# A change to a kernel

A Trainium2 kernel in Tile. Each change is traced through the code before it is run; then its result is given, and at the end why.

## The inputs

From the reference program:

~~~python
D_MODEL = 2048
BATCH = 1
SEQ = 256
DEPTH = 1
EPS = 1e-6
NEG = -1e30
Q_BLOCK = 128
MLA_HEADS = 8
MLA_Q_LORA = 512
MLA_KV_LORA = 256
MLA_NOPE = 128
MLA_ROPE = 64
MLA_V = 128
ROPE_THETA = 10000.0
NSA_HEADS = 16
NSA_GROUPS = 2
NSA_HPG = NSA_HEADS // NSA_GROUPS
NSA_DK = 64
CMP_LEN = 32
CMP_STRIDE = 16
CMP_HIDDEN = 128
SLC_LEN = 64
SLC_TOPK = 16
WINDOW = 512
FORCE_SCORE = 1e4
MIX_WIDTH = MLA_HEADS * MLA_V + NSA_HEADS * NSA_DK
IN_SIZES = (MLA_Q_LORA, MLA_KV_LORA, MLA_ROPE, NSA_HEADS * NSA_DK) + (NSA_GROUPS * NSA_DK,) * 6 + (3 * NSA_HEADS,)
IN_COLS = sum(IN_SIZES)
D_FF = -(-8 * D_MODEL // (3 * 256)) * 256
kernel_name = 'hybrid_mla_nsa_parallel_heads'
_drawn_inputs = setup_inputs
def setup_inputs(seed: int = 0) -> dict:
    key = jax.random.key(seed)
    ks = jax.random.split(key, 24)
    f32 = jnp.float32
    def nrm(k, shape, fan_in):
        return jax.random.normal(k, shape, f32) * (fan_in ** -0.5)
    def gain(k, shape):
        return 1.0 + 0.01 * jax.random.normal(k, shape, f32)
    L = DEPTH
    return {
        'x': jax.random.normal(ks[0], (BATCH, SEQ, D_MODEL), f32),
        'attn_norm_g': gain(ks[1], (L, D_MODEL)),
        'w_in': nrm(ks[2], (L, D_MODEL, IN_COLS), D_MODEL),
        'mla_q_norm_g': gain(ks[3], (L, MLA_Q_LORA)),
        'mla_kv_norm_g': gain(ks[4], (L, MLA_KV_LORA)),
        'w_uq': nrm(ks[5], (L, MLA_Q_LORA, MLA_HEADS * (MLA_NOPE + MLA_ROPE)), MLA_Q_LORA),
        'w_uk': nrm(ks[6], (L, MLA_KV_LORA, MLA_HEADS * MLA_NOPE), MLA_KV_LORA),
        'w_uv': nrm(ks[7], (L, MLA_KV_LORA, MLA_HEADS * MLA_V), MLA_KV_LORA),
        'cmp_pos_k': 0.1 * jax.random.normal(ks[8], (L, CMP_LEN, NSA_DK), f32),
        'cmp_pos_v': 0.1 * jax.random.normal(ks[9], (L, CMP_LEN, NSA_DK), f32),
        'w_cmp_k1': nrm(ks[10], (L, CMP_LEN * NSA_DK, CMP_HIDDEN), CMP_LEN * NSA_DK),
        'w_cmp_k2': nrm(ks[11], (L, CMP_HIDDEN, NSA_DK), CMP_HIDDEN),
        'w_cmp_v1': nrm(ks[12], (L, CMP_LEN * NSA_DK, CMP_HIDDEN), CMP_LEN * NSA_DK),
        'w_cmp_v2': nrm(ks[13], (L, CMP_HIDDEN, NSA_DK), CMP_HIDDEN),
        'w_o': nrm(ks[14], (L, MIX_WIDTH, D_MODEL), MIX_WIDTH),
        'ffn_norm_g': gain(ks[15], (L, D_MODEL)),
        'w_gate': nrm(ks[16], (L, D_MODEL, D_FF), D_MODEL),
        'w_up': nrm(ks[17], (L, D_MODEL, D_FF), D_MODEL),
        'w_down': nrm(ks[18], (L, D_FF, D_MODEL), D_FF),
        'final_norm_g': gain(ks[19], (D_MODEL,)),
    }
def setup_inputs(seed=0):
    import zlib
    import numpy as np
    out = dict(_drawn_inputs(seed))
    spreads = {}
    factors = {'attn_norm_g': 8.0,
     'mla_q_norm_g': 8.0,
     'mla_kv_norm_g': 8.0,
     'cmp_pos_k': 8.0,
     'ffn_norm_g': 30.265,
     'final_norm_g': 33.868,
     'cmp_pos_v': 8.0}
    for name, (base, spread) in spreads.items():
        noise = np.random.default_rng([zlib.crc32(name.encode()), seed]).standard_normal(out[name].shape)
        drawn = base * np.exp(spread * noise) if base else spread * noise
        out[name] = jnp.asarray(drawn.astype(out[name].dtype))
    for name, factor in factors.items():
        out[name] = (out[name] * factor).astype(out[name].dtype)
    return out
~~~

## The kernel

This version passes the check below. Parts that the changes do not touch are left out, as marked.

~~~python
from contextlib import ExitStack
import numpy as np
import concourse.bass as bass
import concourse.tile as tile
from concourse import mybir
from concourse._compat import with_exitstack
F32 = mybir.dt.float32
F32R = mybir.dt.float32r
BF16 = mybir.dt.bfloat16
AF = mybir.ActivationFunctionType
ALU = mybir.AluOpType
AX = mybir.AxisListType
P = 128
S = 256
D = 2048
KD = D // P
FF = 5632
NF = FF // P
NFH = NF // 2
EPS = 1e-6
NEG = -1e30
C_Q, C_KV, C_KR, C_NQ = 0, 512, 768, 832
C_KC, C_VC, C_KS, C_VS, C_KW, C_VW, C_G = 1856, 1984, 2112, 2240, 2368, 2496, 2624
G1W = 880
# ... lines 25 to 30 stand in the diff
        return [("w", k) for k in keys]
    def A(name, i):
        return [(name, i, 0), (name, i, 1)]
    s += [("rb0",)] + w(("q", 0, 0)) + [("gates",)] + w(("q", 0, 1), ("w1k", 0), ("q", 1, 0))
    s += [("rope_k",)] + w(("w1k", 1), ("q", 1, 1), ("w1v", 0), ("cq", 0, 0))
    s += [("ck",)] + w(("w1v", 1), ("cq", 0, 1))
    extra = [A("cq", 1), A("cq", 2), A("cq", 3), A("ckv", 0), A("ckv", 1), [("uk", 0)],
             [("uk", 1), ("uv", 0), ("uv", 1)], [("uq", 0), ("uq", 1), ("uq", 2)],
             [("woN", 0, 0), ("uq", 3), ("woN", 0, 1)]]
    after = {(0, 3): [("cv",)], (3, 0): [("ssq", "q")], (3, 3): [("rb", "q")],
             (5, 0): [("ssq", "kv")], (5, 1): [("rb", "kv")], (8, 0): [("rope", 0)], (8, 1): [("rope", 1)]}
    late = []
    for p in range(9):
        d = (A("q", p + 2) if p + 2 < 8 else []) + extra[p]
        if p < 8:
            s += [("qk", p, 0)]
        for i, k in enumerate(d):
# ... lines 48 to 58 left out
            s += after.get((p, i), [])
    s += [("mqk", 0)]
    extra = [[("woN", 0, 2), ("woN", 0, 3)]]
    for dg in range(1, 4):
        extra += [([("uq", 3 + dg)] if dg < 3 else []) + [("woN", dg, 0), ("woN", dg, 1)],
                  [("woN", dg, 2), ("woN", dg, 3)]]
    for m in range(1, 8):
        d = extra[m - 1]
        s += w(d[0]) + (late if m == 1 else []) + [("mqk", m), ("mt", m - 1)] + w(*d[1:]) + [("mpv", m - 1)]
    s += w(("woM", 0, 0)) + [("mt", 7)] + w(("woM", 0, 1)) + [("mpv", 7)] + w(("woM", 0, 2), ("woM", 0, 3))
    for dg in range(1, 4):
        s += w(("woM", dg, 0), ("woM", dg, 1)) + [("tp", dg - 1)] + w(("woM", dg, 2), ("woM", dg, 3))
    for h in range(2):
        for f in range(h * NFH, (h + 1) * NFH):
            if f == 0:
                s += w(("gate", 0, 0), ("up", 0, 0)) + [("tp", 3)] + w(("gate", 1, 0), ("up", 1, 0))
# ... lines 75 to 122 stand in the diff
                    nc.vector.tensor_sub(lo[:, c0:c2], raw[:, c0:c2], hi[:, c0:c2].bitcast(F32))
                    if c2 < c1:
# ... lines 125 to 135 stand in the diff
def layer_kernel(ctx: ExitStack, tc: tile.TileContext, a: dict, out: bass.AP):
    nc = tc.nc
    order = plan()
    i_w = [i for i, k in enumerate(order) if k[0] != "g1"][0]
    def wsrc(i):
# ... lines 141 to 147 stand in the diff
    cst1 = cp.tile([P, 544], F32, name="cst1")
    ident, maskf, w2 = cst1[:, 0:128], cst1[:, 128:256], cst1[:, 256:384]
    VM = cst1[:, 384:448].rearrange("p (t h c) -> p t h c", t=2, h=2)
    VV = cst1[:, 448:512].rearrange("p (t h c) -> p t h c", t=2, h=2)
    posk, posv = cst1[:, 512:528], cst1[:, 528:544]
    cst2 = cp.tile([P, 640], F32, name="cst2")
    perm, cosT, sinT = cst2[:, 0:128], cst2[:, 128:384], cst2[:, 384:640]
    dummy = cp.tile([P, 2], F32, name="dummy")
    half = cp.tile([P, 2], F32, name="half")
    ones = cp.tile([P, 1], F32, name="ones")
    x = cp.tile([P, 2, D], F32, name="x")
    RB = cp.tile([P, S], F32, name="RB")
    RBq = cp.tile([P, S], F32, name="RBq")
    RBkv = cp.tile([P, S], F32, name="RBkv")
# ... lines 162 to 168 stand in the diff
    nc.scalar.activation(dummy, half, AF.Exp)
    def rms_rstd(dst, ss, n):
        nc.vector.tensor_scalar(dst, ss, 1.0 / n, EPS, op0=ALU.mult, op1=ALU.add)
        nc.gpsimd.tensor_tensor(dst, dst, half, op=ALU.pow)
    def bcast_rows(dst, col, ps):
        for t in range(2):
            nc.tensor.transpose(ps[:, t * P:(t + 1) * P], col[:, t:t + 1].to_broadcast([P, P]), ident)
        nc.scalar.copy(dst, ps[:, 0:S])
    def mmA(ps, hi, lo, act, start, stop):
        nc.tensor.matmul(ps[0:hi.shape[1], :], hi, act, start=start, stop=False)
        nc.tensor.matmul(ps[0:hi.shape[1], 0:S], lo, act[:, 0, :], start=False, stop=stop)
    def mm3(ps, hi, lo, act, start, stop):
        nc.tensor.matmul(ps, hi, act[:, 0, :], start=start, stop=False)
        nc.tensor.matmul(ps, hi, act[:, 1, :], start=False, stop=False)
        nc.tensor.matmul(ps, lo, act[:, 0, :], start=False, stop=stop)
    ps = ctx.enter_context(tc.tile_pool(name="ps", bufs=1, space=bass.MemoryType.PSUM))
    def bank(tag, name):
        return ps.tile([P, 512], F32, tag=tag, name=name, bufs=2 if tag in ("ds", "PT") else 1)
    def bank2(name):
        return ps.tile([P, 2, 512], F32, tag="S1", name=name)
    ctx.enter_context(tc.manual_schedule(engines={mybir.EngineType.PE}))
    steps = iter(program())
# ... lines 191 to 196 stand in the diff
    def evac(pt, rb, name, rows=P, tag="u"):
        u = ap.tile([P, S], F32, tag=tag, name=f"u_{name}", bufs=2 if tag == "u" else 1)
        nc.vector.tensor_mul(u[:rows], pt[:rows, 0:S], rb[:rows])
        return u
    def evac2(pt, rb, name):
        u = ap.tile([P, 2, S], F32, tag="scr", name=f"u_{name}", bufs=3)
        nc.vector.tensor_mul(u, pt.rearrange("p (a c) -> p a c", a=2), rb[:, None, :].to_broadcast([P, 2, S]))
        return u
    hT = hp.tile([P, KD, 2, S], F32R, tag="big", name="hT")
    KS = [ap.tile([P, KSW], F32R, name=f"KS{g}") for g in range(2)]
    KA = [ap.tile([P, KSW], F32R, name=f"KA{g}") for g in range(2)]
    ps_k = [bank("ds", "ps_kc"), bank("ds", "ps_vc"), bank("S0", "ps_krg")]
    s1 = bank2("ps_kskw")
    ps_k += [s1[:, 0, :], s1[:, 1, :]]
    ps_v = [bank("PT", "ps_v0"), bank("PT", "ps_v1")]
    cols = [(0, 128), (128, 256), (256, 368), (368, 496), (496, 624)]
    def after(dst):
        nc.gpsimd.tensor_copy(dst, lo[:, 0:1].bitcast(F32))
    xcs = {}
    for k in range(KD):
        if k in (0, 1, 6, 10):
            c0 = (k + 3) // 4 * 4 if k < 6 else k + 2
            t = xcs[c0] = ap.tile([P, 4, S], F32, tag="xt", name=f"xt{c0}", bufs=2)
            if k == 0:
                nc.sync.dma_start(t[:, 0:1, :], a["xT"][:, 0:1, :])
                W._dma(1)
                nc.sync.dma_start(t[:, 1:4, :], a["xT"][:, 1:4, :])
            else:
                after(t[:, 0, 0:1])
                nc.sync.dma_start(t, a["xT"][:, c0:c0 + 4, :])
        xc = xcs[k - k % 4]
        if k == 3:
            after(cst1[:, 0:1])
            nc.sync.dma_start(cst1, a["c1"])
        if k in (5, 7, 9, 11):
            i = (k - 5) // 2
            t, xs = i // 2, slice(i % 2 * 1024, i % 2 * 1024 + 1024)
            after(x[:, t, xs.start:xs.start + 1])
            nc.sync.dma_start(x[:, t, xs], a["x"][:, t, xs])
        if k == 13:
            after(cst2[:, 0:1])
            nc.sync.dma_start(cst2, a["c2"])
        if k == 14:
            nc.vector.tensor_copy(identb, ident)
            nc.vector.tensor_copy(maskb, maskf[:, None, :].to_broadcast([P, 2, P]))
            for g in range(2):
                nc.gpsimd.dma_start(KA[g][64:70, :], a["augk"])
            for t in range(2):
                for i in range(4):
                    square_sum(t, i)
            nc.vector.tensor_reduce(ssq[:, 1, :, 0], ssq[:, 0, :, :], axis=AX.X, op=ALU.add)
            rms_rstd(rstd[:, 0, :], ssq[:, 1, :, 0], D)
        nc.scalar.activation(hT[:, k, 0, :], xc[:, k % 4, :], AF.Copy, scale=gcols[:, k:k + 1])
# ... lines 250 to 256 stand in the diff
        for t in range(2):
            h_, l_ = hT[:, k, 0, t * P:(t + 1) * P], hT[:, k, 1, t * P:(t + 1) * P]
            nc.tensor.matmul(ps_v[t][:, 0:S], h_, hi[:, 624:880], start=st, stop=False)
            nc.tensor.matmul(ps_v[t][:, 0:S], h_, lo[:, 624:880], start=False, stop=False)
            nc.tensor.matmul(ps_v[t][:, 0:S], l_, hi[:, 624:880], start=False, stop=sp)
    assert next(steps) == ("rb0",)
    bcast_rows(RB, rstd[:, 0, :], bank("O", "ps_rb"))
    kc = evac(ps_k[0], RB, "kc")
    vc = evac(ps_k[1], RB, "vc")
    krg = evac(ps_k[2], RB, "krg", rows=112, tag="krg")
    def blocks_of(src, pos, name):
        t = ap.tile([P, 768], F32, tag="e", name=f"bl_{name}", bufs=4)
        bl = t[:, 0:512].rearrange("p (j g c) -> p j g c", j=16, g=2)
        k2 = t[:, 512:768].rearrange("p (g m) -> p g m", g=2)
        nc.gpsimd.memset(t[:, 0:512], 0.0)
        for g in range(2):
            for l in range(2):
                nc.scalar.copy(k2[64 * l:64 * l + 64, g, :], src[64 * g:64 * g + 64, l:S:2])
        for g in range(2):
            for j in (0, 8):
                nc.gpsimd.tensor_tensor(bl[:, j:j + 8, g, 0:15],
                                        k2[:, g, j:j + 120].rearrange("p (c l) -> p l c", l=8),
                                        pos[:, j:j + 8, None].to_broadcast([P, 8, 15]), op=ALU.add)
        return bl
    def put_keys(u, off, name):
        khi = ap.tile([P, S], F32R, tag="scr", name=f"kh_{name}", bufs=3)
        nc.scalar.copy(khi, u)
        kv = [t.rearrange("p (a c) -> p a c", a=2)[:, :, off:off + P] for t in KS]
        ka = [t.rearrange("p (a c) -> p a c", a=2)[:, :, off:off + P] for t in KA]
        for g in range(2):
            r = slice(64 * g, 64 * g + 64)
# ... lines 288 to 290 left out
            nc.scalar.copy(kv[g][64:128], hv)
# ... lines 292 to 296 left out
    for t in range(2):
        vf = ap.tile([P, S], F32, tag="u", name=f"vf{t}", bufs=2)
        nc.vector.tensor_scalar(vf, ps_v[t][:, 0:S], rstd[:, 0, t:t + 1], None, op0=ALU.mult)
        vf4 = vf.rearrange("p (b c) -> p b c", b=4)
        nc.scalar.copy(V[:, t, :, 0, :], vf4)
        nc.vector.tensor_sub(V[:, t, :, 1, :], vf4, V[:, t, :, 0, :].bitcast(F32))
    def do_gates():
        gp = bank("S0", "ps_g")
        for t in range(2):
            nc.tensor.transpose(gp[:, t * P:t * P + 112], krg[0:112, t * P:(t + 1) * P], ident[0:112, 0:112])
        nc.scalar.activation(gates, gp[:, 0:S].rearrange("p (t c) -> p t c", t=2)[:, :, 64:112], AF.Exp, scale=-1.0)
        nc.vector.tensor_scalar(gates, gates, 1.0, None, op0=ALU.add)
# ... lines 309 to 316 left out
    st = {}
    def compress_hidden(which, j, w):
        if j == 0:
            st["h" + which] = bank("PT" if which == "k" else "O", f"ps_h{which}")
# ... lines 321 to 323 left out
        if j == 1:
# ... lines 325 to 327 left out
            nc.scalar.activation(e, hid, AF.Exp, scale=-1.0)
            nc.vector.tensor_scalar(e, e, 1.0, None, op0=ALU.add)
# ... lines 330 to 332 left out
    def compress_keys():
        o = st["hk"][:, 256:512]
        nc.tensor.matmul(o[0:64, 0:32], w2[:, 0:64], st["hsk"], start=True, stop=True)
        for g in range(2):
            src = o[0:64, 16 * g:16 * g + 16]
            nc.scalar.copy(KS[g][0:64, 256:272], src)
            nc.scalar.copy(KS[g][64:128, 256:272], src)
            nc.vector.tensor_sub(KA[g][0:64, 256:272], src, KS[g][0:64, 256:272].bitcast(F32))
    def compress_values():
# ... lines 342 to 345 left out
        for g in range(2):
            src = o[0:16, 64 * g:64 * g + 64]
            for r in (0, 64):
                nc.scalar.copy(VCS[g][r:r + 16, 0, :], src)
            nc.vector.tensor_sub(VCS[g][32:48, 0, :], src, VCS[g][0:16, 0, :].bitcast(F32))
    def nsa_q(p, pt):
# ... lines 352 to 354 left out
        u = evac(pt, RB, f"q{p}")
        nc.scalar.copy(qs[0:64, 0, :], u[0:64])
        nc.scalar.copy(qs[64:128, 1, :], u[64:128])
# ... lines 358 to 360 left out
        nc.scalar.copy(qa[0:64, 1, :], qs[64:128, 1, :].bitcast(F32))
        st["q", p] = qs, qa
    def nsa_scores(p, hh):
# ... lines 364 to 368 left out
        s0 = bank("S0", f"s0_{h}")
        s1 = bank2(f"s1_{h}")
        q0, q1 = slice(0, P), slice(P, S)
# ... lines 372 to 374 left out
        nc.tensor.matmul(s1[:, 0, 0:272], qs[:, hh, q1], KS[g][:, 0:272], start=True, stop=False)
        nc.tensor.matmul(s1[:, 0, 0:272], qa[0:70, hh, q1], KA[g][0:70, 0:272], start=False, stop=True)
        nc.tensor.matmul(s1[:, 1, 0:256], qs[:, hh, q1], KS[g][:, 272:528], start=True, stop=False)
        nc.tensor.matmul(s1[:, 1, 0:256], qa[0:70, hh, q1], KA[g][0:70, 272:528], start=False, stop=False)
        nc.tensor.matmul(s1[:, 1, 0:256], identb, maskb, start=False, stop=True)
# ... lines 380 to 382 left out
        v1 = s1[:, :, 0:256].rearrange("p b (r k) -> p r b k", r=2)
        nc.vector.tensor_reduce(nm[:, 0, :], v0, axis=AX.X, op=ALU.max)
        nc.vector.tensor_reduce(nm[:, 1, :], v1, axis=AX.XY, op=ALU.max)
        nc.vector.tensor_scalar(nm, nm, -NSA_SCALE, None, op0=ALU.mult)
        nc.vector.tensor_add(sc[:, 0, hh, :], s0[:, 256:272], VM[:, 0, 0, :])
        nc.vector.tensor_add(sc[:, 1, hh, :], s1[:, 0, 256:272], VM[:, 1, 0, :])
        e = ap.tile([P, 768], F32, tag="e", name=f"e{h}", bufs=4)
        for r in range(2):
            nc.scalar.activation(e[:, r * P:(r + 1) * P], v0[:, r, :], AF.Exp, bias=nm[:, 0, r:r + 1],
                                 scale=NSA_SCALE, accum_out=ls[:, 0, r:r + 1])
        for r in range(2):
            ev = e[:, S + r * S:S + (r + 1) * S].rearrange("p (b k) -> p b k", b=2)
            nc.scalar.activation(ev, v1[:, r, :, :], AF.Exp, bias=nm[:, 1, r:r + 1],
                                 scale=NSA_SCALE, accum_out=ls[:, 1, r:r + 1])
        nc.vector.reciprocal(ls, ls)
        nc.vector.tensor_mul(ls, ls, gates[:, :, 3 * h + 1:3 * h + 3])
        for r in range(2):
            w = e[:, r * P:(r + 1) * P]
            nc.scalar.activation(w, w, AF.Copy, scale=ls[:, 0, r:r + 1])
            w = e[:, S + r * S:S + (r + 1) * S]
            nc.vector.tensor_scalar(w, w, ls[:, 1, r:r + 1], None, op0=ALU.mult)
        st["e", p, hh] = e
        if hh == 1:
            mc = ap.tile([P, 2, 2], F32, tag="mc", name=f"mc{p}", bufs=2)
            lc = ap.tile([P, 2, 2], F32, tag="lc", name=f"lc{p}", bufs=2)
            nc.vector.tensor_reduce(mc, sc, axis=AX.X, op=ALU.max)
            nc.vector.tensor_tensor(sc, sc, mc[:, :, :, None].to_broadcast([P, 2, 2, 16]), op=ALU.subtract)
            nc.scalar.activation(sc, sc, AF.Exp, scale=NSA_SCALE)
            nc.vector.tensor_reduce(lc, sc, axis=AX.X, op=ALU.add)
            nc.vector.reciprocal(lc, lc)
            nc.vector.tensor_mul(lc, lc, gates[:, :, 6 * p:6 * p + 6:3])
            nc.vector.tensor_tensor(sc, sc, lc[:, :, :, None].to_broadcast([P, 2, 2, 16]), op=ALU.mult)
            q = PCE[p % 2]
            nc.scalar.copy(q[:, :, :, 0:16], sc)
# ... lines 417 to 419 left out
    def nsa_transpose(p, r):
        ph = ap.tile([P, 2, 384], F32R, tag="ph", name=f"ph{p}_{r}", bufs=2)
        pl = ap.tile([P, 2, 384], F32R, tag="pl", name=f"pl{p}_{r}", bufs=2)
        for hh in range(2):
            pt = bank("PT", f"pt{p}_{r}_{hh}")
            e = st["e", p, hh]
            for i, c in enumerate((r * P, S + r * S, S + r * S + P)):
                nc.tensor.transpose(pt[:, i * P:(i + 1) * P], e[:, c:c + P], ident)
            nc.scalar.copy(ph[:, hh, :], pt[:, 0:384])
            nc.vector.tensor_sub(pl[:, hh, :], pt[:, 0:384], ph[:, hh, :].bitcast(F32))
        st["pt", p, r] = ph, pl
    def nsa_pv(p, r):
        g = p // 4
        if r == 0:
            st["o"] = ps.tile([P, 2, S], F32, tag="O", name=f"o{p}")
        o = st["o"]
        ph, pl = st["pt", p, r]
        for c in range(2):
            v = V[:, c, 2 * r + g].rearrange("p a d -> p (a d)")
            cs = slice(0, S) if c == 0 else slice(S, 384)
# ... lines 440 to 442 left out
    def cmp_transpose(p):
        sc = PCE[p % 2].bitcast(F32)
        pc = bank("O", f"pc{p}")
# ... lines 446 to 448 left out
        nc.scalar.copy(PCT, pc[0:80, :])
    def cmp_pv(p):
# ... lines 451 to 454 left out
        nc.scalar.copy(u[0:64], o[64:128, 0, :])
        nc.scalar.copy(u[64:128], o[0:64, 1, :])
        for hh in range(2):
            rr = slice(64 * hh, 64 * hh + 64)
            nc.vector.tensor_add(u[rr], o[rr, hh, :], u[rr])
        split(oT[:, 8 + p, 0, :], oT[:, 8 + p, 1, :], u)
# ... lines 461 to 465 left out
    QR = oT[:, 4:8]
    def split(dh, dl, u, eng=nc.vector):
        nc.scalar.copy(dh, u)
        eng.tensor_sub(dl, u, dh.bitcast(F32))
    def latent(pt, dst, i, gi, name):
        u = evac(pt, RB, name)
        g = gcols[:, gi:gi + 1]
        if i == 0:
            nc.scalar.activation(sqs[:, 0, :], u, AF.Square)
        else:
            nc.scalar.activation(sqs[:, 1, :], u, AF.Square)
            nc.gpsimd.tensor_add(sqs[:, 0, :], sqs[:, 0, :], sqs[:, 1, :])
        nc.scalar.activation(dst[:, i, 0, :], u, AF.Copy, scale=g)
        nc.vector.scalar_tensor_tensor(dst[:, i, 1, :], u, g, dst[:, i, 0, :].bitcast(F32),
                                       op0=ALU.mult, op1=ALU.subtract)
    def latent_sum(name):
        which, n = (1, 512) if name == "q" else (2, 256)
        sp = bank("ds", f"ps_ss{name}")
        for t in range(2):
            nc.tensor.matmul(sp[:, t:t + 1], sqs[:, 0, t * P:(t + 1) * P], ones, start=True, stop=True)
        rms_rstd(rstd[:, which, :], sp[:, 0:2], n)
    def latent_rows(name):
        which, rb = (1, RBq) if name == "q" else (2, RBkv)
        bcast_rows(rb, rstd[:, which, :], bank("ds", f"ps_rb{name}"))
    def rope_key():
        rp = bank("S0", "ps_ropek")
# ... lines 492 to 496 left out
        split(KRH[0:64], KRL[0:64], t[0:64])
        nc.scalar.copy(KRH[64:128], KRH[0:64].bitcast(F32))
        nc.vector.tensor_copy(KRL[64:128], KRL[0:64].bitcast(F32))
    def rope_queries(j):
        u = st["qr", j]
        if j == 0:
            st["rope"] = bank2("ps_ropeq")
# ... lines 504 to 511 left out
        nc.scalar.copy(q[0:64, :, 0, :], u[0:64])
        nc.scalar.copy(q[64:128, :, 1, :], u[64:128])
        nc.vector.tensor_sub(q[64:128, :, 0, :], u[0:64], q[0:64, :, 0, :].bitcast(F32))
        nc.vector.tensor_sub(q[0:64, :, 1, :], u[64:128], q[64:128, :, 1, :].bitcast(F32))
    def mla_scores(m):
        hh, qn, qr = m % 2, st["qn", m], QR[:, m // 2]
        sb = bank("S0", f"ms_{m}")
        hr = slice(64 * hh, 64 * hh + 64)
        for t, sv in ((0, sb[:, 0:P]), (1, sb[:, P:384])):
            q_ = slice(t * P, (t + 1) * P)
# ... lines 522 to 530 left out
        nc.vector.tensor_reduce(nm[:, 0, 0:1], sb[:, 0:P], axis=AX.X, op=ALU.max)
        nc.vector.tensor_reduce(nm[:, 0, 1:2], sb[:, P:384], axis=AX.X, op=ALU.max)
        nc.vector.tensor_scalar(nm[:, 0, :], nm[:, 0, :], -MLA_SCALE, None, op0=ALU.mult)
        e = ap.tile([P, 768], F32, tag="e", name=f"me{m}", bufs=4)
        for t, c in ((0, slice(0, P)), (1, slice(P, 384))):
            nc.scalar.activation(e[:, c], sb[:, c], AF.Exp, bias=nm[:, 0, t:t + 1], scale=MLA_SCALE,
                                 accum_out=ls[:, 0, t:t + 1])
        nc.vector.reciprocal(ls[:, 0, :], ls[:, 0, :])
        for t, c in ((0, slice(0, P)), (1, slice(P, 384))):
            nc.vector.tensor_scalar(e[:, c], e[:, c], ls[:, 0, t:t + 1], None, op0=ALU.mult)
        st["me", m] = e
    def mla_transpose(m):
        e = st["me", m]
        pt = bank("PT", f"mpt{m}")
        for i in range(3):
            nc.tensor.transpose(pt[:, i * P:(i + 1) * P], e[:, i * P:(i + 1) * P], ident)
        ph = ap.tile([P, 2, 384], F32R, tag="ph", name=f"mph{m}", bufs=2)
        pl = ap.tile([P, 2, 384], F32R, tag="pl", name=f"mpl{m}", bufs=2)
        split(ph[:, 0, :], pl[:, 0, :], pt[:, 0:384])
        st["mp", m] = ph, pl
    def mla_pv(m):
        ph, pl = st["mp", m]
        o = ps.tile([P, 2, S], F32, tag="O", name=f"mo{m}")
        mc = slice(m * P, (m + 1) * P)
        for c in range(2):
            cs = slice(0, S) if c == 0 else slice(S, 384)
# ... lines 557 to 560 left out
        split(oT[:, m, 0, :], oT[:, m, 1, :], o[:, 0, :])
    def transpose_x(dg):
        for k2 in range(2):
            tp = bank("S0" if k2 == 0 else "O", f"tp{dg}_{k2}")
            for kk in range(2):
                k = 4 * dg + 2 * k2 + kk
                for t in range(2):
                    nc.tensor.transpose(tp[:, kk * S + t * P:kk * S + (t + 1) * P], x[:, t, k * P:(k + 1) * P], ident)
            for kk in range(2):
                k = 4 * dg + 2 * k2 + kk
                g = gcols[:, 16 + k:17 + k]
                src = tp[:, kk * S:(kk + 1) * S]
                nc.scalar.activation(h2T[:, k, 0, :], src, AF.Copy, scale=g)
                nc.vector.scalar_tensor_tensor(h2T[:, k, 1, :], src, g, h2T[:, k, 0, :].bitcast(F32),
                                               op0=ALU.mult, op1=ALU.subtract)
    def w_in_block(key, w):
        name, i, j = key
        hi, lo = w
        if j == 0:
            st["in"] = bank("O" if (name, i) == ("q", 0) else "ds", f"ps_{name}{i}")
        for kk in range(8):
            k, c = 8 * j + kk, slice(kk * P, (kk + 1) * P)
            mm3(st["in"][:, 0:S], hi[:, c], lo[:, c], hT[:, k], k == 0, k == KD - 1)
        if j == 1:
            if name == "q":
                nsa_q(i, st["in"])
            elif name == "cq":
# ... lines 588 to 590 left out
    def w_uk(j, w):
        hi, lo = w
        for i in range(2):
            m = 4 * j + 2 * i
            pt = bank("ds", f"ps_kn{m}")
            for b in range(2):
                for k in range(2):
                    c = slice((4 * i + 2 * b + k) * P, (4 * i + 2 * b + k + 1) * P)
                    mm3(pt[:, b * S:(b + 1) * S], hi[:, c], lo[:, c], ckvT[:, k], k == 0, k == 1)
            u = evac2(pt, RBkv, f"kn{m}")
            split(KN[:, m:m + 2, 0, :], KN[:, m:m + 2, 1, :], u, nc.gpsimd)
    def w_uv(j, w):
        hi, lo = w
        for t in range(2):
            pt = bank("ds", f"ps_mv{j}{t}")
            for k in range(2):
                h_, l_ = ckvT[:, k, 0, t * P:(t + 1) * P], ckvT[:, k, 1, t * P:(t + 1) * P]
                wh, wl = hi[:, k * 512:(k + 1) * 512], lo[:, k * 512:(k + 1) * 512]
                nc.tensor.matmul(pt, h_, wh, start=k == 0, stop=False)
                nc.tensor.matmul(pt, h_, wl, start=False, stop=False)
                nc.tensor.matmul(pt, l_, wh, start=False, stop=k == 1)
            vf = ap.tile([P, 512], F32, tag="scr", name=f"mvf{j}{t}", bufs=3)
            cs = slice(j * 512, (j + 1) * 512)
            nc.scalar.activation(vf, pt, AF.Copy, scale=rstd[:, 2, t:t + 1])
            split(VMM[:, t, 0, cs], VMM[:, t, 1, cs], vf, nc.gpsimd)
    def w_uq(j, w):
        hi, lo = w
        pt = bank("ds" if j < 3 else "S0" if j == 3 else "PT", f"ps_uq{j}")
        for b in range(2):
            for k in range(4):
                c = slice((4 * b + k) * P, (4 * b + k + 1) * P)
                mm3(pt[:, b * S:(b + 1) * S], hi[:, c], lo[:, c], cqT[:, k], k == 0, k == 3)
        u = evac2(pt, RBq, f"uq{j}")
        if j < 2:
            st["qr", j] = u
        else:
            for b in range(2):
                m = 2 * (j - 2) + b
                qn = ap.tile([P, 2, S], F32R, tag="qa" if b else "qs", name=f"qn{m}", bufs=2)
                split(qn[:, 0, :], qn[:, 1, :], u[:, b, :])
                st["qn", m] = qn
    def w_o(key, w):
        name, dg, j = key
        hi, lo = w
        c0 = 2 * j + (8 if name == "woN" else 0)
        if j == 0:
            if dg % 2 == 0:
                st["wo"] = [bank("ds", f"{name}{dg}_{t}") for t in range(2)]
            else:
                b = bank2(f"{name}{dg}")
                st["wo"] = [b[:, 0, :], b[:, 1, :]]
        pts = st["wo"]
        for k in range(2):
            wh, wl = hi[:, k * 512:(k + 1) * 512], lo[:, k * 512:(k + 1) * 512]
            for t in range(2):
                h_, l_ = oT[:, c0 + k, 0, t * P:(t + 1) * P], oT[:, c0 + k, 1, t * P:(t + 1) * P]
                first, last = j == 0 and k == 0, j == 3 and k == 1
                nc.tensor.matmul(pts[t], h_, wh, start=first, stop=False)
                nc.tensor.matmul(pts[t], h_, wl, start=False, stop=False)
                nc.tensor.matmul(pts[t], l_, wh, start=False, stop=last)
        if j == 3:
            for t in range(2):
                xs = x[:, t, dg * 512:(dg + 1) * 512]
                nc.vector.tensor_add(xs, xs, pts[t])
            if name == "woM":
                for t in range(2):
                    square_sum(t, dg)
    KN = VMM = h2T = None
    W.share = 256
    for step in steps:
        op, args = step[0], step[1:]
        if op == "w":
            key = args[0]
            n = key[0]
            if n == "gate":
                break
            if n == "uk" and KN is None:
                big = hp.tile([P, KD, 2, S], F32R, tag="big", name="kn_v")
                KN = big[:, 0:8]
# ... lines 670 to 676 stand in the diff
                compress_hidden(n[2], key[1], w)
            elif n in ("woN", "woM"):
                w_o(key, w)
            else:
                {"uk": w_uk, "uv": w_uv, "uq": w_uq}[n](key[1], w)
        else:
            {"gates": do_gates, "rope_k": rope_key, "ck": compress_keys, "cv": compress_values,
             "ssq": latent_sum, "rb": latent_rows, "rope": rope_queries, "qk": nsa_scores, "t": nsa_transpose,
             "pv": nsa_pv, "tc": cmp_transpose, "pvc": cmp_pv, "mqk": mla_scores, "mt": mla_transpose,
             "mpv": mla_pv, "tp": transpose_x}[op](*args)
    def gate_up(key, w):
# ... lines 688 to 716 stand in the diff
            nc.scalar.copy(t2[:, b, :], pt[:, S:])
# ... lines 718 to 725 stand in the diff
            step = next(steps)
            if step[0] == "rb2":
# ... lines 728 to 788 stand in the diff
    w_in, w_o = inp["w_in"][0], inp["w_o"][0]
    g1 = np.concatenate([w_in[:, C_KC:C_KC + 128], w_in[:, C_VC:C_VC + 128], w_in[:, C_KR:C_KR + 64],
                         w_in[:, C_G:C_G + 48], w_in[:, C_KS:C_KS + 128], w_in[:, C_KW:C_KW + 128],
                         w_in[:, C_VS:C_VS + 128], w_in[:, C_VW:C_VW + 128]], axis=1).reshape(KD, P, G1W)
    uq = inp["w_uq"][0].reshape(512, 8, 192)
    uqs = [uq[:, 2 * j:2 * j + 2, 128:].reshape(512, 128) for j in range(4)] + [uq[:, m, :128] for m in range(8)]
    uk, uv = inp["w_uk"][0], inp["w_uv"][0]
    w1 = {n: inp["w_cmp_" + n + "1"][0].reshape(16, P, P).transpose(1, 0, 2).reshape(P, 2048) for n in "kv"}
    order = [k for k in plan() if k[0] != "g1"]
    w = np.empty((len(order), P, 1024), np.float32)
    base = {"q": C_NQ, "cq": C_Q, "ckv": C_KV}
    for i, k in enumerate(order):
        n = k[0]
# ... lines 802 to 804 left out
        elif n in ("w1k", "w1v"):
            w[i] = w1[n[2]][:, k[1] * 1024:(k[1] + 1) * 1024]
        elif n == "uk":
            w[i] = np.concatenate([_chunks(uk, 0, 2, m * P, (m + 1) * P) for m in range(4 * k[1], 4 * k[1] + 4)], 1)
        elif n == "uv":
            w[i] = _chunks(uv, 0, 2, 512 * k[1], 512 * k[1] + 512)
        elif n == "uq":
            w[i] = np.concatenate([_chunks(uqs[b], 0, 4, 0, P) for b in (2 * k[1], 2 * k[1] + 1)], 1)
        elif n == "woN":
            w[i] = _chunks(w_o, 8 + 2 * k[2], 10 + 2 * k[2], 512 * k[1], 512 * k[1] + 512)
        elif n == "woM":
            w[i] = _chunks(w_o, 2 * k[2], 2 * k[2] + 2, 512 * k[1], 512 * k[1] + 512)
        elif n in ("gate", "up"):
            w[i] = _chunks(inp["w_" + n][0], 8 * k[2], 8 * k[2] + 8, k[1] * P, (k[1] + 1) * P)
        elif n == "down":
            r = k[1] * NFH + 2 * k[3]
# ... lines 821 to 823 left out
    return g1, w
# ... lines 825 to 827 left out
def _constants():
# ... lines 829 to 853 left out
    one = np.ones(KSW)
    c["augk"] = np.stack([pos, one, one, pos, one, one]).astype(np.float32)
# ... lines 856 to 858 left out
    sl = slope - sh
    rows = []
    for s_ in (sh, sl):
        st = -s_[:, None] * t[None, :]
# ... lines 863 to 866 left out
def kernel(**inputs):
# ... lines 868 to 872 left out
    arr["g1"], arr["w"] = _pack(inp)
    x0 = inp["x"][0]
    arr["xT"] = x0.T.reshape(KD, P, S).transpose(1, 0, 2)
    arr["x"] = x0.reshape(2, P, D).transpose(1, 0, 2)
# ... lines 877 to 881 left out
    arr["gfin"] = np.broadcast_to(inp["final_norm_g"][None, :], (P, D))
    pv = [np.ascontiguousarray(arr.pop(n)).reshape(P, -1) for n in
          ("ident", "maskf", "w2", "VM", "VV", "posk", "posv", "perm", "cosT", "sinT")]
    arr["c1"], arr["c2"] = np.concatenate(pv[:7], 1), np.concatenate(pv[7:], 1)
# ... lines 886 to 889 left out
    out = nc.dram_tensor("out_0_dram", (1, S, D), mybir.dt.from_np(np.dtype("float32")), kind="ExternalOutput").ap()
# ... lines 891 to 894 left out
~~~

## The check

Each version is built for the chip and then run in the instruction-level simulator with its race detector on. The run must end, and the outputs must be finite and agree with the reference within bounds. A version can fail by a data race, a semaphore race, a deadlock, NaN or inf, wrong values, a read of memory that it has not written, or a refusal by the build. The simulator fills memory that was never written with NaN and refuses most reads of bytes that still belong to an earlier tile. Tile gives a tile its slot at its first write; tiles of one tag take their slots in the order in which the code first writes them, while other ready work may be reordered; a deadlock over slots is found when the kernel is built.

## Change 1, to the kernel above

~~~diff
--- before.py
+++ after.py
@@ -25,6 +25,13 @@
 KSW = 544
 MLA_SCALE = 192.0 ** -0.5
 NSA_SCALE = 0.125
+NS = 3
+UNITS = ("B11", "P1", "P3", "P2", "B22", "P4", "B21")
+LOADS = {"B11": (0, 0), "P1": (0, 1), "P3": (1, 1), "P4": (1, 0)}
+SUMS = {"P1": ("B11", "B12"), "P3": ("B12", "B22"), "P2": ("P1", "B22"), "P4": ("P2", "B21")}
+RAW_OF = {"B11": "B11", "P1": "B12", "P3": "B22", "P4": "B21"}
+A11, A12, A22, S1, S2, S3, S4 = range(7)
+PRODUCT = {"B11": (A11, 1), "P1": (S1, 5), "P3": (S3, 7), "P2": (S2, 6), "B22": (S4, 3), "P4": (A22, 4), "B21": (A12, 2)}
 def program():
     s = [("w", ("g1", k)) for k in range(KD)]
     def w(*keys):
@@ -75,48 +82,82 @@
                 s += [("rb2",)] + w(("gate", 0, 1), ("up", 0, 1), ("gate", 1, 1), ("up", 1, 1))
             elif f > 1:
                 s += w(*A("gate", f), *A("up", f))
-        s += [("w", ("down", h, dg, j)) for dg in range(4) for j in range(NFH // 2)]
+        for p in range(2):
+            for i in range(NS):
+                s += [("sw", u, h, p, i) for u in UNITS]
+            for j in range(2 * NS, NFH // 2):
+                s += w(("down", h, 2 * p, j), ("down", h, 2 * p + 1, j))
     return s
+def loads(step):
+    if step[0] == "w":
+        return [step[1]]
+    if step[0] == "sw" and step[1] in LOADS:
+        u, h, p, i = step[1:]
+        r, c = LOADS[u]
+        return [("down", h, 2 * p + c, 2 * i + r)]
+    return []
 def plan():
-    return [k[1] for k in program() if k[0] == "w"]
+    return [k for s in program() for k in loads(s)]
 def width(key):
     return G1W if key[0] == "g1" else 1024
 class Stream:
     DMA_AHEAD = 3
     SPLIT_AHEAD = 2
-    def __init__(self, nc, pool, order, src):
-        self.nc, self.pool, self.order, self.src = nc, pool, order, src
-        self.raw, self.done = {}, {}
-        self.nd = self.ns = self.nu = 0
+    SUM_AHEAD = 4
+    def __init__(self, nc, pool, src):
+        self.nc, self.pool, self.src = nc, pool, src
+        self.units = [s for s in program() if s[0] in ("w", "sw")]
+        self.order = plan()
+        self.raw, self.done, self.parts = {}, {}, {}
+        self.nd = self.ns = self.nu = self.nr = self.na = 0
         self.cuts = {0: (0, 368, G1W)}
-        self.apart = {}
         self.share = 0
+        self.raws = (pool, "wraw", 3)
     def _dma(self, upto):
         while self.nd < min(upto, len(self.order)):
             i = self.nd
             w = width(self.order[i])
-            t = self.pool.tile([P, 1024], F32, tag="wraw", name=f"wraw{i}", bufs=self.DMA_AHEAD)
+            pool, tag, bufs = self.raws
+            t = pool.tile([P, 1024], F32, tag=tag, name=f"wraw{i}", bufs=bufs)
             cut = self.cuts.get(i, (0, w))
             for c0, c1 in zip(cut, cut[1:]):
                 self.nc.sync.dma_start(t[:, c0:c1], self.src(i)[:, c0:c1])
             self.raw[i] = t
             self.nd += 1
+    def _take(self):
+        i = self.nr
+        self.nr += 1
+        self._dma(i + 1)
+        return i, self.raw.pop(i)
+    def _sum(self, upto):
+        while self.na < min(upto, len(self.units)):
+            u = self.units[self.na]
+            if u[0] == "w":
+                self.parts[self.na] = self._take()
+            else:
+                what, at = u[1], u[2:]
+                if what in RAW_OF:
+                    self.parts[at, RAW_OF[what]] = self._take()[1]
+                if what in SUMS:
+                    x, y = (self.parts[at, n] for n in SUMS[what])
+                    t = self.parts[at, what] = self.pool.tile([P, 1024], F32, tag="wraw", name=f"{what}_{self.na}", bufs=3)
+                    eng = self.nc.vector if what == "P2" else self.nc.gpsimd
+                    eng.tensor_add(t, x, y)
+                self.parts[self.na] = None, self.parts[at, what]
+            self.na += 1
     def _split(self, upto):
         nc = self.nc
-        while self.ns < min(upto, len(self.order)):
-            i = self.ns
-            self._dma(i + 1)
-            raw = self.raw.pop(i)
-            if self.order[i][0] in ("w1k", "w1v"):
+        while self.ns < min(upto, len(self.units)):
+            i, u = self.ns, self.units[self.ns]
+            self._sum(i + 1)
+            n, raw = self.parts.pop(i)
+            if u[0] == "w" and u[1][0] in ("w1k", "w1v"):
                 self.done[i] = raw
             else:
-                w = width(self.order[i])
-                if i in self.apart:
-                    hi, lo = (self.apart[i].tile([P, 1024], F32R, name=f"w{n}{i}") for n in ("hi", "lo"))
-                else:
-                    hi, lo = (self.pool.tile([P, 1024], F32R, tag=f"w{n}", name=f"w{n}{i}", bufs=3)
-                              for n in ("hi", "lo"))
-                cut = self.cuts.get(i, (0, w))
+                w = width(u[1]) if u[0] == "w" else 1024
+                hi = self.pool.tile([P, 1024], F32R, tag="whi", name=f"whi{i}", bufs=4)
+                lo = self.pool.tile([P, 1024], F32R, tag="wlo", name=f"wlo{i}", bufs=3)
+                cut = self.cuts.get(n, (0, w))
                 for c0, c1 in zip(cut, cut[1:]):
                     nc.scalar.copy(hi[:, c0:c1], raw[:, c0:c1])
                     c2 = c1 - self.share
@@ -125,11 +166,12 @@
                         nc.gpsimd.tensor_sub(lo[:, c2:c1], raw[:, c2:c1], hi[:, c2:c1].bitcast(F32))
                 self.done[i] = (hi, lo)
             self.ns += 1
-    def get(self, key):
+    def get(self, *unit):
         i = self.nu
-        assert self.order[i] == key, (self.order[i], key)
+        assert self.units[i] == unit, (self.units[i], unit)
         self.nu += 1
-        self._dma(i + self.DMA_AHEAD)
+        self._dma(self.nr + self.DMA_AHEAD - 1)
+        self._sum(i + (self.SUM_AHEAD if unit[0] == "sw" else self.SPLIT_AHEAD))
         self._split(i + self.SPLIT_AHEAD)
         return self.done.pop(i)
 @with_exitstack
@@ -141,7 +183,7 @@
         return a["g1"][i] if i < i_w else a["w"][i - i_w]
     cp = ctx.enter_context(tc.tile_pool(name="consts", bufs=1))
     wp = ctx.enter_context(tc.tile_pool(name="weights", bufs=1))
-    W = Stream(nc, wp, order, wsrc)
+    W = Stream(nc, wp, wsrc)
     gcols = cp.tile([P, 38], F32, name="gcols")
     identb = cp.tile([P, P], BF16, name="identb")
     maskb = cp.tile([P, 2, P], BF16, name="maskb")
@@ -162,7 +204,6 @@
     rstd = cp.tile([P, 4, 2], F32, name="rstd")
     ssq = cp.tile([P, 2, 2, 4], F32, name="ssq")
     gates = cp.tile([P, 2, 48], F32, name="gates")
-    oT = cp.tile([P, 16, 2, S], F32R, name="oT")
     nc.gpsimd.memset(half, -0.5)
     nc.gpsimd.memset(ones, 1.0)
     nc.sync.dma_start(gcols, a["gcols"])
@@ -191,6 +232,7 @@
     att = ctx.enter_context(ExitStack())
     hp = ctx.enter_context(tc.tile_pool(name="hT", bufs=1))
     ap = att.enter_context(tc.tile_pool(name="att", bufs=1))
+    oT = ap.tile([P, 16, 2, S], F32R, name="oT")
     def square_sum(t, i):
         sq = ap.tile([P, 512], F32, tag="scr", name="sq", bufs=3)
         nc.scalar.activation(sq, x[:, t, i * 512:(i + 1) * 512], AF.Square, accum_out=ssq[:, 0, t, i:i + 1])
@@ -250,7 +292,7 @@
         nc.vector.scalar_tensor_tensor(hT[:, k, 1, :], xc[:, k % 4, :], gcols[:, k:k + 1],
                                        hT[:, k, 0, :].bitcast(F32), op0=ALU.mult, op1=ALU.subtract)
         assert next(steps) == ("w", ("g1", k))
-        hi, lo = W.get(("g1", k))
+        hi, lo = W.get("w", ("g1", k))
         st, sp = k == 0, k == KD - 1
         for pt, (c0, c1) in zip(ps_k, cols):
             mm3(pt[0:c1 - c0, 0:S], hi[:, c0:c1], lo[:, c0:c1], hT[:, k], st, sp)
@@ -670,7 +712,7 @@
                 VMM = big[:, 8:16].rearrange("p (t s a) h c -> p t s (a h c)", t=2, s=2)
             if n == "woM" and h2T is None:
                 h2T = hp.tile([P, KD, 2, S], F32R, tag="big", name="h2T")
-            w = W.get(key)
+            w = W.get("w", key)
             if n in ("q", "cq", "ckv"):
                 w_in_block(key, w)
             elif n in ("w1k", "w1v"):
@@ -688,29 +730,29 @@
         n, f, j = key
         hi, lo = w
         if j == 0:
-            st[n, f] = bank("ds" if n == "gate" else "PT", f"{n}{f}")
+            tag = "PT" if n == "up" else "ds" if f < NFH else ("S0", "O")[f % 2]
+            st[n, f] = bank(tag, f"{n}{f}")
         for kk in range(8):
             k, c = 8 * j + kk, slice(kk * P, (kk + 1) * P)
             mmA(st[n, f], hi[:, c], lo[:, c], h2T[:, k], k == 0, k == KD - 1)
     W.share = 0
     while step[0] == "w":
-        gate_up(step[1], W.get(step[1]))
+        gate_up(step[1], W.get(*step))
         step = next(steps)
     transpose_x(*step[1:])
     nc.vector.tensor_reduce(ssq[:, 1, :, 0], ssq[:, 0, :, :], axis=AX.X, op=ALU.add)
     rms_rstd(rstd[:, 3, :], ssq[:, 1, :, 0], D)
     att.close()
     fp = ctx.enter_context(tc.tile_pool(name="ffn", bufs=1))
-    aT = fp.tile([P, NFH, 2, S], F32R, name="aT")
-    gfin = fp.tile([P, D], F32, name="gfin")
-    nc.gpsimd.dma_start(gfin, a["gfin"])
-    W.apart = {len(order) - 2: fp, len(order) - 1: fp}
-    def next_weights(*key):
-        assert next(steps) == ("w", key)
-        return W.get(key)
+    NN = NFH - 4 * NS
+    aN = fp.tile([P, NN, 2, S], F32R, name="aN")
+    aS = fp.tile([P, NS, 2, 2, 7, P], F32R, name="aS")
+    W.raws = (fp, "raw", 5)
+    def temp(name):
+        return fp.tile([P, 512], F32, tag="t", name=name, bufs=8)
     def activate(h, f):
-        t2 = fp.tile([P, 2, S], F32, tag="t2", name=f"t2_{h}_{f}", bufs=2)
-        u = fp.tile([P, 2, S], F32, tag="gu", name=f"u_{h}_{f}", bufs=2)
+        t2 = temp(f"t2_{h}_{f}").rearrange("p (b s) -> p b s", b=2)
+        u = temp(f"u_{h}_{f}").rearrange("p (b s) -> p b s", b=2)
         sl = fp.tile([P, S], F32, tag="sl", name=f"sl_{h}_{f}", bufs=2)
         for b, n in enumerate(("gate", "up")):
             pt = st[n, h * NFH + f]
@@ -718,8 +760,55 @@
             nc.vector.tensor_add(t2[:, b, :], pt[:, 0:S], t2[:, b, :])
         nc.gpsimd.tensor_mul(u, t2, RB[:, None, :].to_broadcast([P, 2, S]))
         nc.scalar.activation(sl, u[:, 0, :], AF.Silu)
-        nc.vector.tensor_mul(u[:, 1, :], sl, u[:, 1, :])
-        split(aT[:, f, 0, :], aT[:, f, 1, :], u[:, 1, :])
+        if f >= 4 * NS:
+            nc.vector.tensor_mul(u[:, 1, :], sl, u[:, 1, :])
+            split(aN[:, f - 4 * NS, 0, :], aN[:, f - 4 * NS, 1, :], u[:, 1, :])
+            return
+        v = fp.tile([P, S], F32, tag="av", name=f"av_{h}_{f}", bufs=4)
+        nc.vector.tensor_mul(v, sl, u[:, 1, :])
+        if f % 4 < 2:
+            st["a", f % 4] = v
+            return
+        one, two = st["a", f % 4 - 2], v
+        a11, a21, a12, a22 = one[:, 0:P], one[:, P:S], two[:, 0:P], two[:, P:S]
+        c = temp(f"c_{h}_{f}").rearrange("p (b s) -> p b s", b=4)
+        s1, s2, s3, s4 = (c[:, b, :] for b in range(4))
+        nc.gpsimd.tensor_sub(s1, a22, a21)
+        nc.gpsimd.tensor_sub(s3, a11, a21)
+        nc.gpsimd.tensor_add(s2, a11, s1)
+        nc.gpsimd.tensor_sub(s4, a12, s2)
+        dst = aS[:, f // 4, f % 2]
+        split(dst[:, 0, A11, :], dst[:, 1, A11, :], a11)
+        split(dst[:, 0, A12:A22 + 1, :], dst[:, 1, A12:A22 + 1, :], two.rearrange("p (b s) -> p b s", b=2))
+        split(dst[:, 0, S1:, :], dst[:, 1, S1:, :], c)
+    def mm_tile(pt, hi, lo, left, first, last):
+        for k in range(2):
+            wh, wl = hi[:, k * 512:(k + 1) * 512], lo[:, k * 512:(k + 1) * 512]
+            h_, l_ = left(k)
+            nc.tensor.matmul(pt, h_, wh, start=first and k == 0, stop=False)
+            nc.tensor.matmul(pt, h_, wl, start=False, stop=False)
+            nc.tensor.matmul(pt, l_, wh, start=False, stop=last and k == 1)
+    def final(t, done):
+        for dg in done:
+            xs = x[:, t, dg * 512:(dg + 1) * 512]
+            nc.scalar.activation(temp(f"fsq{dg}{t}"), xs, AF.Square, accum_out=ssq[:, 0, t, dg:dg + 1])
+            if dg < 2:
+                nc.gpsimd.tensor_mul(xs, xs, gfin[:, dg * 512:(dg + 1) * 512])
+        if done[-1] < 3:
+            return
+        r = rstd[:, 0, t:t + 1]
+        nc.vector.tensor_reduce(ssq[:, 1, t, 1:2], ssq[:, 0, t, :], axis=AX.X, op=ALU.add)
+        nc.vector.tensor_scalar(r, ssq[:, 1, t, 1:2], 1.0 / D, EPS, op0=ALU.mult, op1=ALU.add)
+        nc.gpsimd.tensor_tensor(r, r, half[:, 0:1], op=ALU.pow)
+        for dg in (0, 2, 1, 3):
+            c0, c1 = dg * 512, (dg + 1) * 512
+            xv = x[:, t, c0:c1]
+            if dg >= 2:
+                nc.vector.scalar_tensor_tensor(xv, xv, r, gfin[:, c0:c1], op0=ALU.mult, op1=ALU.mult)
+            else:
+                nc.scalar.activation(xv, xv, AF.Copy, scale=r)
+            nc.sync.dma_start(out[0, t * P:(t + 1) * P, c0:c1], xv)
+    gfin = None
     for h in range(2):
         done = 0
         while done < NFH:
@@ -728,61 +817,67 @@
                 bcast_rows(RB, rstd[:, 3, :], bank2("ps_rb2")[:, 0, :])
                 continue
             n, f, j = step[1]
-            gate_up(step[1], W.get(step[1]))
+            gate_up(step[1], W.get(*step))
             if (n, j) == ("up", 1):
                 activate(h, f - h * NFH)
                 done += 1
-        for dg in range(4):
-            if dg % 2 == 0:
-                dn = bank2(f"dn{h}_{dg}")
-                pts = [dn[:, 0, :], dn[:, 1, :]]
-            else:
-                pts = [bank("S0", f"dn{h}_{dg}_0"), bank("O", f"dn{h}_{dg}_1")]
-            last = h == 1 and dg == 3
-            ntile = NFH // 2
-            def down(t, j, w):
-                hi, lo = w
-                for k in range(2):
-                    f = 2 * j + k
-                    wh, wl = hi[:, k * 512:(k + 1) * 512], lo[:, k * 512:(k + 1) * 512]
-                    h_, l_ = aT[:, f, 0, t * P:(t + 1) * P], aT[:, f, 1, t * P:(t + 1) * P]
-                    nc.tensor.matmul(pts[t], h_, wh, start=f == 0, stop=False)
-                    nc.tensor.matmul(pts[t], h_, wl, start=False, stop=False)
-                    nc.tensor.matmul(pts[t], l_, wh, start=False, stop=f == NFH - 1)
+        W.DMA_AHEAD = 5
+        if h == 1:
+            gfin = hp.tile([P, D], F32, tag="big", name="gfin")
+            nc.gpsimd.dma_start(gfin, a["gfin"])
+        for p in range(2):
+            two = bank2(f"m67_{h}{p}")
+            tags = ("S0", "O", "ds", "ds") if h == 0 else ("ds", "ds", "S0", "O")
+            m = {6: two[:, 0, :], 7: two[:, 1, :]}
+            m |= {n: bank(t, f"m{n}_{h}{p}") for n, t in zip((1, 5, 3, 4), tags)}
+            m |= {n: bank("PT", f"m{n}_{h}{p}") for n in (2, 8)}
+            cols = [slice((2 * p + c) * 512, (2 * p + c + 1) * 512) for c in range(2)]
+            x11, x12, x21, x22 = (x[:, t, c] for t in range(2) for c in cols)
+            for i in range(NS):
+                for unit in UNITS:
+                    step = next(steps)
+                    assert step == ("sw", unit, h, p, i)
+                    hi, lo = W.get(*step)
+                    form, to = PRODUCT[unit]
+                    mm_tile(m[to], hi, lo, lambda k: (aS[:, i, k, 0, form, :], aS[:, i, k, 1, form, :]), i == 0,
+                            i == NS - 1 and to in (1, 5, 6, 7))
+            e, u, v, w = (temp(f"e{n}_{h}{p}") for n in range(4))
+            nc.scalar.copy(e, m[1])
+            nc.gpsimd.tensor_add(x11, x11, e)
+            nc.vector.tensor_sub(u, e, m[6])
+            nc.vector.tensor_add(w, u, m[5])
+            nc.gpsimd.tensor_sub(x12, x12, w)
+            nc.vector.tensor_add(u, u, m[7])
+            nc.vector.tensor_add(v, u, m[5])
+            nc.gpsimd.tensor_add(x21, x21, u)
+            nc.gpsimd.tensor_sub(x22, x22, v)
+            def plain(t, c, j, w):
+                to = {(0, 0): 2, (0, 1): 3, (1, 0): 4, (1, 1): 8}[t, c]
+                mm_tile(m[to], *w, lambda k: tuple(aN[:, 2 * j - 4 * NS + k, b, t * P:(t + 1) * P] for b in range(2)),
+                        to == 8 and j == 2 * NS, j == NFH // 2 - 1)
+            end = h == 1 and p == 1
             held = []
-            for j in range(ntile):
-                w = next_weights("down", h, dg, j)
-                down(0, j, w)
-                if last and j >= ntile - 4:
-                    held.append((j, w))
-                else:
-                    down(1, j, w)
-            for t in range(2):
-                if t == 1:
-                    for j, w in held:
-                        down(1, j, w)
-                xs = x[:, t, dg * 512:(dg + 1) * 512]
-                nc.vector.tensor_add(xs, xs, pts[t])
-                if h == 0:
-                    continue
-                sq = fp.tile([P, 512], F32, tag="sq", name=f"fsq{dg}{t}", bufs=2)
-                nc.scalar.activation(sq, xs, AF.Square, accum_out=ssq[:, 0, t, dg:dg + 1])
-                if not last:
-                    nc.gpsimd.tensor_mul(xs, xs, gfin[:, dg * 512:(dg + 1) * 512])
-                    continue
-                r = rstd[:, 0, t:t + 1]
-                nc.vector.tensor_reduce(ssq[:, 1, t, 1:2], ssq[:, 0, t, :], axis=AX.X, op=ALU.add)
-                nc.vector.tensor_scalar(r, ssq[:, 1, t, 1:2], 1.0 / D, EPS, op0=ALU.mult, op1=ALU.add)
-                nc.gpsimd.tensor_tensor(r, r, half[:, 0:1], op=ALU.pow)
-                for c0, c1 in ((0, 512), (512, 1024), (1024, 1536), (1536, 2048)):
-                    xv = x[:, t, c0:c1]
-                    if c0 == 1536:
-                        nc.vector.scalar_tensor_tensor(xv, xv, r, gfin[:, c0:c1], op0=ALU.mult, op1=ALU.mult)
-                    elif c0 == 512:
-                        nc.scalar.activation(xv, xv, AF.Copy, scale=r)
+            for j in range(2 * NS, NFH // 2):
+                for c in range(2):
+                    step = next(steps)
+                    assert step == ("w", ("down", h, 2 * p + c, j))
+                    w = W.get(*step)
+                    plain(0, c, j, w)
+                    if end and j >= NFH // 2 - 2:
+                        held.append((c, j, w))
                     else:
-                        nc.vector.tensor_scalar(xv, xv, r, None, op0=ALU.mult)
-                    nc.sync.dma_start(out[0, t * P:(t + 1) * P, c0:c1], xv)
+                        plain(1, c, j, w)
+            nc.vector.tensor_add(x11, x11, m[2])
+            nc.vector.tensor_add(x12, x12, m[3])
+            if h == 1:
+                final(0, (2 * p, 2 * p + 1))
+            for b in range(2):
+                for c, j, w in held:
+                    if c == b:
+                        plain(1, c, j, w)
+                nc.vector.tensor_add((x21, x22)[b], (x21, x22)[b], m[4 if b == 0 else 8])
+                if h == 1:
+                    final(1, (2 * p + b,))
 def _chunks(w, k0, k1, c0, c1):
     return w[k0 * P:k1 * P, c0:c1].reshape(k1 - k0, P, c1 - c0).transpose(1, 0, 2).reshape(P, -1)
 def _pack(inp):
~~~

### Trace

1. The hunks in order.
 - Constants: `NS = 3`, `UNITS`, `LOADS`, `SUMS`, `RAW_OF`, `PRODUCT` are added, and the form indices run 0..6.
 - `program()`/`plan()`: the down part becomes "sw" units plus plain tiles j = 6..10.
 - `Stream`: a unit list and `_sum` are added. `W.apart` goes. `whi` gets bufs 4, `wlo` bufs 3, `wraw` bufs 3; raw tiles can move to another pool.
 - `oT` moves from `cp` to the attention pool.
 - Gates of the second half go to banks S0/O.
 - The ffn pool gets `aN`, `aS`, `raw` (5), `t` (8) and `av` (4). `gfin` moves to tag "big".
 - `activate`, `mm_tile`, `final` and the down loop are rewritten.

2. Is the seven-product algebra right? Write D = B11+B12+B22. From `SUMS`, P2 = D, P4 = D+B21, P1 = B11+B12, P3 = B12+B22. From `activate`, s1 = a22-a21, s3 = a11-a21, s2 = a11+a22-a21, s4 = a12-s2.
 - x11: m1+m2 = a11·B11 + a12·B21.
 - x12: -(m1-m6+m5) + m3 = a11·B12 + a11·B22 + (a22-a21)·B22 + s4·B22 = a11·B12 + a12·B22.
 - x21: m1-m6+m7 = a21·B11 - a22·D; adding m4 = a22·(D+B21) gives a21·B11 + a22·B21.
 - x22: -(u+m5) = a22·D - a21·B11 - (a22-a21)(B11+B12) = a21·B12 + a22·B22.
 All four blocks agree.

3. Do activations and weights pair up? Weight tile j holds f = 2j, 2j+1. For i, `2 * i + r` gives f = 4i,4i+1 (r=0) and 4i+2,4i+3 (r=1). `activate` stores f%4<2 as `one` and the others as `two`, into `aS[:, f // 4, f % 2]`. `two` fills forms 1..2, a12 and a22; `c` fills 3..6. Plain tiles read `aN` at 2j-12+k, 0..9 for j = 6..10, and NN = 22-12 = 10. Indices agree.

4. Are the PSUM groups sound? In h=0, m1/m5 use S0/O, m3/m4 the two ds, m2/m8 the two PT, m6/m7 the two banks of S1: eight banks. Each product has its own bank, so a `start` cannot clear another group's bits (the Trainium skill's PSUM page gives the whole bank as the zero region). m8 starts at `to == 8 and j == 2 * NS`; m2, m3, m4 continue from the products with start false. GpSimd reads only SBUF copies `e, u, v, w`, never m[n], and each VectorE add has one PSUM input. This closes.

5. Do the `wraw` sums fit three slots? First trip: P1, P3, P2 take three; P4 takes P1's slot, which frees after P1's split and the P2 sum, both coded earlier. The next P1 needs P3's slot, freed by P3's split. Raw tiles: five of tag `raw`; B11 is read by its split and P1, B12 by P1 and P3, B22 by P3, P2 and its own split. Every reader precedes the load that would reuse the slot, or depends only on earlier PE work. No cycle here.

6. `gfin` in tag "big" takes the slot of `h2T`. It is created for h == 1 after the last gate/up tile, and `final` runs only for h == 1, so it is loaded before any read. `temp` has 8 slots; e, u, w, v are all written and consumed in the same pass.

7. SBUF in the ffn phase: `wp` 10×4096 = 40960; `aN` 20480, `aS` 43008, `raw` 20480, `t` 16384, `sl` 2048, `av` 4096, together 106496; "big" 32768; `cp` roughly 26 KB with x at 16384. About 206000 against about 212,800 bytes. The attention total has left-out tiles and cannot be formed. The ffn sum gives no refusal.

8. Removed block: `W.apart = {len(order) - 2: fp, len(order) - 1: fp}` gave the last two weight tiles separate space, because the tail holds four weight tiles. What replaces it? The new tail is `if end and j >= NFH // 2 - 2: held.append((c, j, w))`. NFH//2 = 11, so j = 9 and 10, with c = 0, 1 each: held = (0,9), (1,9), (0,10), (1,10). Four hi/lo pairs. The new pools are `tag="whi", ..., bufs=4` and `tag="wlo", ..., bufs=3`.

9. Walk the last trip (h=1, p=1) for the lo tiles. Call them L1..L4.
 - L1 of (0,9): read by `plain(0, 0, 9, w)`; its other reader `plain(1, 0, 9, w)` is deferred.
 - L2 of (1,9) and L3 of (0,10): likewise.
 - L4 of (1,10): `_split` writes it with `nc.vector.tensor_sub(lo..., raw..., hi...)`. This is its first write and needs a slot of three, all of which hold L1, L2, L3.
 The earliest release is L1's, after the deferred `plain(1, 0, 9, w)`. That call stands in `for b in range(2): for c, j, w in held`, after the j loop.

10. Can the PE reach `plain(1, 0, 9, w)` first? The PE is under `tc.manual_schedule(engines={mybir.EngineType.PE})`, so its stream keeps code order, and the Trainium skill's tensor-engine page has matmuls start and complete in program order. Ahead of it in that stream is `plain(0, 1, 10, w)`, whose `mm_tile` issues `nc.tensor.matmul(pt, h_, wl, ...)` with wl = L4. So the matmul waits on L4, L4 on L1's slot, and L1's release on a matmul behind the waiting one. The cycle is closed.

11. Could anything break the cycle? `lo` is made for every unit except `w1k`/`w1v`; these are `down` units, so L4 is a real `wlo` tile. No later assignment changes the 3. The `hi` side has four slots and suffices, so only `lo` is short. Reordering on VectorE or ScalarE frees no slot, since the missing release is a PE read.

12. Weighing: algebra, banks, raw slots and indices close. The slot cycle on `wlo` in the last column pair is independent of timing and is found while the kernel is built, before any simulation could show another fault. The forecast is a deadlock over slots at build time.

Verdict before the run: it deadlocks (chance of passing: 4 in 100).

### Result

The version deadlocked.

~~~text
DeadlockException: Deadlock detected!
Tile wlo389_10625 (needed by I-10627, InstTensorTensor from kernel.py::164) is waiting for a slot of tag 'wlo' of pool 'weights' (bufs=3); all of that tag's slots are held by wlo386_10589, wlo387_10605, wlo388_10615.
If the tiles on a line above must be live at the same time, raise bufs= for their tag or give some of them another tag.
  line 986, in kernel: with _tile.TileContext(nc, schedule_with_timeline_sim=True) as tc:
~~~

## Trying a fix

Steps 8 to 10 found this fault. The message's wlo386, wlo387 and wlo388 are L1 to L3, holding all three slots of tag 'wlo', and wlo389 is L4. A repair must supply a fourth low tile; the ffn pool has room and leaves the attention total alone.

~~~diff
--- before.py
+++ after.py
@@ -157,5 +157,6 @@
                 w = width(u[1]) if u[0] == "w" else 1024
                 hi = self.pool.tile([P, 1024], F32R, tag="whi", name=f"whi{i}", bufs=4)
-                lo = self.pool.tile([P, 1024], F32R, tag="wlo", name=f"wlo{i}", bufs=3)
+                pool, tag, bufs = (self.raws[0], "wlast", 1) if i == len(self.units) - 1 else (self.pool, "wlo", 3)
+                lo = pool.tile([P, 1024], F32R, tag=tag, name=f"wlo{i}", bufs=bufs)
                 cut = self.cuts.get(n, (0, w))
                 for c0, c1 in zip(cut, cut[1:]):
~~~

The last unit's low part no longer asks for a slot that a deferred matmul holds, so the PE can reach the held products; the four high parts already have four slots. By then `self.raws[0]` is `fp`. The new risk is 4096 bytes in the ffn phase: about 206000 becomes about 210100, below about 212,800. Small left-out tiles could add to that, and the deadlock may have hidden a numeric fault, but the algebra in the trace closes. Chance of passing: 89 in 100.

The patched version passed the check.

The pass confirms that a low tile outside tag `wlo` ends the cycle and that the ffn phase holds 4096 more bytes; the patched version was not run on a chip. It cures the fault and adds no order. All four deferred products stay, at the price of that space. So the sentence above that a repair must supply a fourth low tile says too much: `if end and j >= NFH // 2 - 2:` could be narrowed, with a test on `c` as well, to defer only three pairs, which would fit three slots. That version was not run.

## Why change 1 failed

The rule comes from the code, three slots and a fixed PE order: a tile whose last reader is deferred keeps its slot, so a matmul ahead of the deferred readers cannot get its tile when the tiles they still hold fill every slot of the tag. Before the change four pairs were held as well, but `W.apart` put the last two in `fp`, outside the weight tags.

On a chip. The build stops while the instructions are being ordered, so no program exists and nothing reaches a chip.

The trace in hindsight. The forecast was right, and for the right cause. Steps 8 to 10 decided it: the removed `W.apart`, the held pairs counted against `bufs`, and the PE order. Recounted, 40960 bytes for the weight pool, 106496 for the ffn pool, the eight banks, the ten plain `aN` rows and the four block products all hold. The attention total, which step 7 could not form, is settled by the run: the patch adds nothing to that phase, and the patched version was built and passed, values included.

To carry over. When a change removes separate storage for tiles whose last use is deferred, lowers the `bufs` of their tag or defers more of them, count the tiles held at once against `bufs` of each tag, hi and lo apart, and check whether the fixed PE order reads the newest before it releases the oldest.
